# Two-layer conformer-style block with feed-forward, attention, convolution and state-space branches

A Trainium2 kernel in Tile, and a series of changes to it. Each change is traced through the code, then its result is given.

Each of the two layers runs a feed-forward block, a mixer with attention, convolution and S5 branches, and a second feed-forward block on a [128, 8, 256] activation kept in SBUF. Weights stream through the sync queue in chunks, and each chunk is split into a rounded `hi` and a remainder `lo` so that three matmuls stand for one product. `Recorder` does not issue most instructions at once: `add` records each with edges from overlapping accesses, and from every recorded user of the tile whose slot a new tile will take. `schedule` then picks instructions by estimated time and rank, and `flush` issues them in that order under `manual_schedule`. Tile places the semaphores.

## The inputs

The reference program's inputs, by name, type and shape:

~~~text
x: float32 [1, 256, 1024]
ffn1_norm: float32 [2, 1024]
ffn1_w_up: float32 [2, 1024, 5632]
ffn1_w_down: float32 [2, 2816, 1024]
mix_norm: float32 [2, 1024]
w_in: float32 [2, 1024, 5376]
b_gate: float32 [2, 3072]
s5_lambda_re: float32 [2, 16, 64]
s5_lambda_im: float32 [2, 16, 64]
s5_log_dt: float32 [2, 16]
s5_b_re: float32 [2, 16, 64, 16]
s5_b_im: float32 [2, 16, 64, 16]
s5_c_re: float32 [2, 16, 16, 64]
s5_c_im: float32 [2, 16, 16, 64]
s5_d: float32 [2, 256]
s5_w_glu: float32 [2, 256, 512]
w_br_s5: float32 [2, 256, 1024]
attn_q_gain: float32 [2, 64]
attn_k_gain: float32 [2, 64]
attn_rel_bias: float32 [2, 8, 257]
w_br_attn: float32 [2, 512, 1024]
conv_w_dw: float32 [2, 31, 256]
conv_b_dw: float32 [2, 256]
conv_ln_g: float32 [2, 256]
conv_ln_b: float32 [2, 256]
w_br_conv: float32 [2, 256, 1024]
w_out: float32 [2, 1024, 1024]
ffn2_norm: float32 [2, 1024]
ffn2_w_up: float32 [2, 1024, 5632]
ffn2_w_down: float32 [2, 2816, 1024]
~~~

## The kernel

This version passes the check below.

~~~python
from contextlib import ExitStack
import numpy as np
import concourse.bass as bass
import concourse.tile as tile
from concourse import mybir
from concourse._compat import with_exitstack
from concourse.masks import make_identity
F32 = mybir.dt.float32
F32R = mybir.dt.float32r
I32 = mybir.dt.int32
AF = mybir.ActivationFunctionType
ALU = mybir.AluOpType
AX = mybir.AxisListType
PSUM = bass.MemoryType.PSUM
L, P, T, DM, DFF = 2, 128, 256, 1024, 2816
KD, KF = DM // P, DFF // P
EPS = 1e-6
NH, HD = 8, 64
CW = 31
U0, Q0, K0, V0, Z0, G0 = 0, 2, 6, 10, 14, 18
CHT = 8
MAGIC = 12582912.0
TWO_PI = 6.283185307179586
C1 = float(np.float32(6.28125))
C2 = 4058.0 / 2097152.0
C3 = float(TWO_PI - 6.28125 - 4058.0 / 2097152.0)
LN2H = 0.693359375
LN2L = float(np.log(2.0) - 0.693359375)
LOG2E = float(1.0 / np.log(2.0))
def _cols(name, nk, cols):
    return [(name, k, c) for c in cols for k in range(nk)]
def plan():
    out = []
    for l in range(L):
        for f in ("ffn1", "ffn2"):
            o = []
            for i in range(KF):
                o += _cols(f + "_w_up", KD, (i, KF + i))
            o += _cols(f + "_w_down", KF, range(KD))
            if f == "ffn1":
                o += _cols("w_in", KD, (U0, U0 + 1))
                for c0 in (Q0, K0, V0):
                    o += [("w_in", k, c0 + c) for k in range(KD) for c in range(4)]
                o += _cols("w_in", KD, (Z0, Z0 + 2, Z0 + 1, Z0 + 3))
                o += _cols("w_in", KD, range(G0, G0 + 24))
                o += _cols("w_br_attn", 4, range(KD))
                o += _cols("w_br_conv", 2, range(KD))
                o += _cols("s5_w_glu", 2, (0, 2, 1, 3))
                o += _cols("w_br_s5", 2, range(KD))
                o += _cols("w_out", KD, range(KD))
            out += [(l,) + t for t in o]
    return out
PLAN = plan()
INDEX = {t: i for i, t in enumerate(PLAN)}
NCH = -(-len(PLAN) // CHT)
PCOLS = {}
_n = 0
for _name, _w in (("g1", 8), ("gm", 8), ("g2", 8), ("bg", 24), ("dw", 62), ("db", 2), ("lg", 2), ("lb", 2),
                  ("sd", 2), ("lre", 8), ("lim", 8), ("ldt", 8), ("qg", 1), ("kg", 1),
                  ("ct", 512)):
    PCOLS[_name] = (_n, _n + _w)
    _n += _w
NPC, NSM = _n, PCOLS["ct"][0]
TMP = dict(ev=3, th=2, sq=2, sa=1, sc=1, sz=1, mc=4, s=2, pt=1, cv=2)
BANKS = dict(mm=3, at=2, y=1, pq=1, ax=1)
class Op:
    __slots__ = ("eng", "cost", "lat", "rank", "call", "succ", "npred", "ready", "start", "seq")
def _aps(vals):
    return [v for v in vals if isinstance(v, bass.AP)]
class Engine:
    def __init__(self, rec, real, eng):
        self._r, self._real, self._e = rec, real, eng
    def __getattr__(self, name):
        fn = getattr(self._real, name)
        def call(*args, **kw):
            self._r.add(self._e, name, fn, args, kw)
        return call
class Recorder:
    def __init__(self, nc):
        self.ops, self.hist, self.rank = [], {}, 0
        self.rings, self.users, self.first = {}, {}, {}
        self.tensor = Engine(self, nc.tensor, "pe")
        self.vector = Engine(self, nc.vector, "dve")
        self.scalar = Engine(self, nc.scalar, "act")
        self.sync = Engine(self, nc.sync, "sp")
        self.gpsimd = Engine(self, nc.gpsimd, "pool")
    def tile(self, pool, tag, bufs, shape, dt, name):
        t = pool.tile(shape, dt, name=name, tag=tag, bufs=bufs)
        key = t.tensor.name
        ring = self.rings.setdefault((id(pool), tag), [])
        ring.append(key)
        if len(ring) > bufs:
            self.first[key] = ring[-1 - bufs]
        return t
    @staticmethod
    def region(ap):
        if not hasattr(ap.tensor, "tag"):
            return None
        dims = [tuple(d) for d in ap.ap]
        step = max(dims[0][0], 1)
        p0, f0 = divmod(ap.offset, step)
        if ap.space == PSUM:
            return ap.tensor.name, 0, P, 0, 1 << 30
        return ap.tensor.name, p0, p0 + dims[0][1], f0, f0 + sum(a * (n - 1) for a, n in dims[1:]) + 1
    def add(self, eng, name, fn, args, kw):
        op = Op()
        op.eng, op.call, op.rank, op.seq = eng, (fn, args, kw), self.rank, len(self.ops)
        if eng == "pe" and op.rank > 0:
            op.rank = -1
        op.succ, op.npred = [], 0
        outs = _aps([kw.get("out", args[0] if args else None), kw.get("accum_out")])
        ins = _aps(list(args[0 if "out" in kw else 1:]) + [v for k, v in kw.items() if k not in ("out", "accum_out")])
        op.cost, op.lat = self.price(eng, name, outs, ins, kw)
        preds = {}
        for aps, write in ((ins, False), (outs, True)):
            for ap in aps:
                r = self.region(ap)
                if r is None:
                    continue
                if write and r[0] in self.first:
                    for o in self.users[self.first[r[0]]]:
                        preds[o.seq] = o
                h = self.hist.setdefault(r[0], [])
                keep = []
                for e in h:
                    q, o, w = e
                    hit = o is not op and q[1] < r[2] and r[1] < q[2] and q[3] < r[4] and r[3] < q[4]
                    if hit and (write or w):
                        preds[o.seq] = o
                    if not (hit and write and q[1] >= r[1] and q[2] <= r[2] and q[3] >= r[3] and q[4] <= r[4]):
                        keep.append(e)
                keep.append((r, op, write))
                self.hist[r[0]] = keep
                self.users.setdefault(r[0], []).append(op)
        for o in preds.values():
            o.succ.append(op)
            op.npred += 1
        self.ops.append(op)
    @staticmethod
    def price(eng, name, outs, ins, kw):
        n = 1
        for d in list(outs[0].ap)[1:]:
            n *= d[1]
        if name == "dma_start":
            return (0.5, 1.8 + 2.5e-3 * n) if eng == "sp" else (1.0, 2.0 + 2.5e-3 * n)
        if eng == "pe":
            if name == "transpose":
                return 0.112, 0.2
            slow = kw["rhs"].dtype != F32R or n < 256
            return max(n / 2400.0 * (4 if slow else 1) + 0.0025, 0.03), 0.2
        if eng == "act":
            return 0.12 + n / 1200.0 + (0.1 if kw.get("accum_out") is not None else 0), 0.2
        if name == "reciprocal":
            return 0.06 + 8 * n / 960.0, 0.16
        if name == "tensor_reduce":
            n = 1
            for d in list(ins[0].ap)[1:]:
                n *= d[1]
        fast = name in ("tensor_scalar", "tensor_copy") and all(a.space != PSUM for a in outs + ins)
        scal = 0.06 if any(a.free_size() == 1 for a in ins) and n > 1 else 0
        return SLACK * (0.068 + scal + n / (1920.0 if fast else 960.0)), 0.16
    def schedule(self):
        import heapq
        engs = ("pe", "dve", "act", "sp", "pool")
        free = dict.fromkeys(engs, 0.0)
        wait = {e: [] for e in engs}
        can = {e: [] for e in engs}
        for op in self.ops:
            op.ready = 0.0
            if op.npred == 0:
                heapq.heappush(wait[op.eng], (0.0, op.seq, op))
        order = []
        left = len(self.ops)
        while left:
            best = None
            for e in engs:
                t = free[e]
                if not can[e]:
                    if not wait[e]:
                        continue
                    t = max(t, wait[e][0][0])
                if best is None or t < best[0]:
                    best = (t, e)
            t, e = best
            while wait[e] and wait[e][0][0] <= t:
                _, q, op = heapq.heappop(wait[e])
                heapq.heappush(can[e], (op.rank, q, op))
            _, q, op = heapq.heappop(can[e])
            op.start = t
            free[e] = t + op.cost
            order.append(op)
            left -= 1
            for s in op.succ:
                lat = op.lat if not (op.eng == "pe" == s.eng) else 0.0
                if s.eng == "pe" and op.eng != "pe":
                    lat += MARGIN
                s.ready = max(s.ready, t + op.cost + lat)
                s.npred -= 1
                if s.npred == 0:
                    heapq.heappush(wait[s.eng], (s.ready, s.seq, s))
        self.length = max(free.values())
        return order
    def flush(self, tc):
        with tc.manual_schedule():
            for op in self.schedule():
                fn, args, kw = op.call
                fn(*args, **kw)
MARGIN = 0.2
SLACK = 1.02
RAW = 3
RANKS = (1, 2, 3)
class Builder:
    def __init__(self, ctx, tc, x_d, w_d, p_d, s_d, b_d, out_d):
        self.tc, self.real, self.nc = tc, tc.nc, Recorder(tc.nc)
        self.x_d, self.w_d, self.p_d, self.s_d, self.b_d, self.out_d = x_d, w_d, p_d, s_d, b_d, out_d
        pool = lambda name, bufs=1, **kw: ctx.enter_context(tc.tile_pool(name=name, bufs=bufs, **kw))
        self.const = pool("const")
        self.res = pool("res")
        self.chunk = pool("chunk")
        self.big = pool("big")
        self.tp = pool("tp")
        self.sm = pool("sm", 2)
        self.ps = pool("ps", space=PSUM)
        self.chunks = {}
        self.fetched = 0
        self.uid = 0
    def nm(self, s):
        self.uid += 1
        return f"{s}_{self.uid}"
    def tile(self, pool, shape, dt, tag, bufs=1):
        return self.nc.tile(pool, tag, bufs, shape, dt, self.nm(tag))
    def tmp(self, tag, w=T):
        return self.tile(self.tp, [P, w], F32, tag, TMP[tag])
    def small(self, w, s="s", dt=F32):
        return self.tile(self.sm, [P, w], dt, f"{s}{w}", 1 if w in (8, 24) else 2)
    def bank(self, tag="mm"):
        return self.tile(self.ps, [P, 512], F32, tag, BANKS[tag])
    def rank(self, r):
        self.nc.rank = r
    def fetch(self, upto):
        nc = self.nc
        while self.fetched <= min(upto, NCH - 1):
            c = self.fetched
            n = min(CHT, len(PLAN) - c * CHT) * P
            raw = self.tile(self.chunk, [P, CHT * P], F32, "raw", RAW)
            hi = self.tile(self.chunk, [P, CHT * P], F32R, "hi", 4)
            lo = self.tile(self.chunk, [P, CHT * P], F32R, "lo", 4)
            parts = [(0, 256), (256, 1024)] if c == 0 else [(0, n)]
            for a, b in parts:
                nc.sync.dma_start(out=raw[:, a:b], in_=self.w_d[c, :, a:b])
                nc.scalar.copy(out=hi[:, a:b], in_=raw[:, a:b])
                nc.vector.tensor_tensor(out=lo[:, a:b], in0=raw[:, a:b], in1=hi[:, a:b].bitcast(F32),
                                        op=ALU.subtract)
            self.chunks[c] = (hi, lo)
            self.chunks.pop(c - 12, None)
            self.fetched += 1
    def wt(self, key, n=1):
        i = INDEX[key]
        c, o = divmod(i, CHT)
        self.fetch(c + 2)
        hi, lo = self.chunks[c]
        s = slice(o * P, (o + n) * P)
        return hi[:, s], lo[:, s]
    def prod(self, out, keys, ops, ks, start, stop):
        nc = self.nc
        for n, k in enumerate(ks):
            wh, wl = self.wt(keys + (k,) if not callable(keys) else keys(k))
            xh, xl = ops[0][:, k, :], ops[1][:, k, :]
            nc.tensor.matmul(out, lhsT=wh, rhs=xh, start=start and n == 0, stop=False)
            nc.tensor.matmul(out, lhsT=wh, rhs=xl, start=False, stop=False)
            nc.tensor.matmul(out, lhsT=wl, rhs=xh, start=False, stop=stop and n == len(ks) - 1)
    def block(self, out, l, name, c, ops, nk, lo=0, hi=None):
        hi = nk if hi is None else hi
        self.prod(out, lambda k: (l, name, k, c), ops, range(lo, hi), lo == 0, hi == nk)
    def pair(self, outs, l, name, cs, ops, nk):
        for o, c in zip(outs, cs):
            self.block(o, l, name, c, ops, nk, 0, nk - 1)
        for o, c in zip(outs, cs):
            self.block(o, l, name, c, ops, nk, nk - 1, nk)
    def rsqrt(self, v, w):
        nc = self.nc
        y = self.small(w, "y")
        t = self.small(w, "nt")
        nc.vector.tensor_scalar(out=y.bitcast(I32), in0=v.bitcast(I32), scalar1=-0.5, scalar2=float(0x5F3759DF),
                                op0=ALU.mult, op1=ALU.add)
        for _ in range(3):
            nc.vector.tensor_tensor(out=t, in0=y, in1=y, op=ALU.mult)
            nc.vector.scalar_tensor_tensor(out=t, in0=t, scalar=-0.5, in1=v, op0=ALU.mult, op1=ALU.mult)
            nc.vector.scalar_tensor_tensor(out=y, in0=t, scalar=1.5, in1=y, op0=ALU.add, op1=ALU.mult)
        return y
    def col_rsqrt(self, terms, inv_n, eps=EPS):
        nc = self.nc
        ps = self.bank("ax")
        for t in range(2):
            for n, a in enumerate(terms):
                nc.tensor.matmul(ps[:, t:t + 1], lhsT=a[:, t * P:(t + 1) * P], rhs=self.ones[:, :1],
                                 start=n == 0, stop=n == len(terms) - 1)
        v = self.small(2, "v")
        nc.vector.tensor_scalar(out=v, in0=ps[:, :2], scalar1=inv_n, scalar2=eps, op0=ALU.mult, op1=ALU.add)
        return self.rsqrt(v, 2)
    def spread(self, rc, out):
        nc = self.nc
        dg = self.tmp("sq")
        for t in range(2):
            nc.vector.tensor_scalar(out=dg[:, t * P:(t + 1) * P], in0=self.ident, scalar1=rc[:, t:t + 1],
                                    scalar2=None, op0=ALU.mult)
        ps = self.bank("ax")
        nc.tensor.matmul(ps[:, :T], lhsT=self.ones, rhs=dg, start=True, stop=True)
        nc.scalar.copy(out=out, in_=ps[:, :T])
    def norm_start(self, gname, l):
        self.acc = self.tile(self.res, [P, T], F32, "acc")
        self.xh = self.tile(self.res, [P, KD, T], F32R, "xh")
        self.xl = self.tile(self.res, [P, KD, T], F32R, "xl")
        self.g = self.par(l, gname)
    def norm_block(self, j):
        nc = self.nc
        x = self.x[:, j, :]
        g = self.g[:, j:j + 1]
        nc.scalar.activation(out=self.xh[:, j, :], in_=x, func=AF.Copy, scale=g)
        nc.vector.scalar_tensor_tensor(out=self.xl[:, j, :], in0=x, scalar=g, in1=self.xh[:, j, :].bitcast(F32),
                                       op0=ALU.mult, op1=ALU.subtract)
        if j == 0:
            nc.scalar.activation(out=self.acc, in_=x, func=AF.Square)
        else:
            sq = self.tmp("sq")
            nc.scalar.activation(out=sq, in_=x, func=AF.Square)
            nc.vector.tensor_tensor(out=self.acc, in0=self.acc, in1=sq, op=ALU.add)
    def norm_end(self):
        self.rank(-2)
        self.rc = self.col_rsqrt([self.acc], 1.0 / DM)
        self.rb = self.tile(self.res, [P, T], F32, "rb")
        self.spread(self.rc, self.rb)
        self.rank(0)
    def par(self, l, name):
        a, b = PCOLS[name]
        return self.params[l][:, a:b]
    def ffn(self, l, name, after=None, fill=()):
        nc = self.nc
        up, down = name + "_w_up", name + "_w_down"
        ops = (self.xh, self.xl)
        ah = self.tile(self.big, [P, KF, T], F32R, "A")
        al = self.tile(self.big, [P, KF, T], F32R, "B")
        fill = list(fill)
        rb = None
        for i in range(KF):
            if i == 0:
                pa, pb = self.bank(), self.bank()
                sa, sb = pa[:, :T], pb[:, T:]
                self.pair((sa, sb), l, up, (i, KF + i), ops, KD)
                self.norm_end()
                rb = self.rb
            else:
                pa = self.bank()
                sa, sb = pa[:, :T], pa[:, T:]
                self.block(sa, l, up, i, ops, KD)
                self.block(sb, l, up, KF + i, ops, KD)
            t = self.tmp("ev")
            nc.vector.tensor_tensor(out=t, in0=sa, in1=rb, op=ALU.mult)
            th = self.tmp("th")
            nc.scalar.activation(out=th, in_=t, func=AF.Tanh, scale=0.5)
            nc.vector.scalar_tensor_tensor(out=t, in0=th, scalar=1.0, in1=t, op0=ALU.add, op1=ALU.mult)
            nc.vector.tensor_tensor(out=t, in0=t, in1=sb, op=ALU.mult)
            nc.scalar.copy(out=ah[:, i, :], in_=t)
            nc.vector.tensor_tensor(out=al[:, i, :], in0=t, in1=ah[:, i, :].bitcast(F32), op=ALU.subtract)
            if i == 0:
                self.rank(4)
                for f in fill:
                    f()
                self.rank(0)
        if after is not None:
            self.norm_start(*after)
        outs = {}
        def evac(j, ps):
            t = self.tmp("ev")
            nc.vector.scalar_tensor_tensor(out=t, in0=ps, scalar=0.25, in1=rb, op0=ALU.mult, op1=ALU.mult)
            nc.vector.tensor_tensor(out=self.x[:, j, :], in0=self.x[:, j, :], in1=t, op=ALU.add)
            if after is not None:
                self.norm_block(j)
            else:
                nc.sync.dma_start(out=self.out_d[:, j, :], in_=self.x[:, j, :])
        for j in range(KD):
            ps = self.bank()
            self.block(ps[:, :T], l, down, j, (ah, al), KF)
            evac(j, ps[:, :T])
    def exp_small(self, v, w):
        nc = self.nc
        ts = nc.vector.tensor_scalar
        stt = nc.vector.scalar_tensor_tensor
        x, n, r, p, e = (self.small(w, s) for s in ("ex", "en", "er", "ep", "ee"))
        ts(out=x, in0=v, scalar1=-88.0, scalar2=88.7, op0=ALU.max, op1=ALU.min)
        ts(out=n, in0=x, scalar1=LOG2E, scalar2=MAGIC, op0=ALU.mult, op1=ALU.add)
        ts(out=n, in0=n, scalar1=MAGIC, scalar2=None, op0=ALU.subtract)
        stt(out=r, in0=n, scalar=-LN2H, in1=x, op0=ALU.mult, op1=ALU.add)
        stt(out=r, in0=n, scalar=-LN2L, in1=r, op0=ALU.mult, op1=ALU.add)
        cs = [1.0 / 40320, 1.0 / 5040, 1.0 / 720, 1.0 / 120, 1.0 / 24, 1.0 / 6, 0.5]
        ts(out=p, in0=r, scalar1=cs[0], scalar2=cs[1], op0=ALU.mult, op1=ALU.add)
        for c in cs[2:]:
            nc.vector.tensor_tensor(out=p, in0=p, in1=r, op=ALU.mult)
            ts(out=p, in0=p, scalar1=c, scalar2=None, op0=ALU.add)
        nc.vector.tensor_tensor(out=p, in0=p, in1=r, op=ALU.mult)
        nc.vector.tensor_tensor(out=p, in0=p, in1=r, op=ALU.mult)
        nc.vector.tensor_tensor(out=p, in0=p, in1=r, op=ALU.add)
        ts(out=e.bitcast(I32), in0=n, scalar1=127.0, scalar2=8388608.0, op0=ALU.add, op1=ALU.mult)
        out = self.small(w, "eo")
        stt(out=out, in0=p, scalar=1.0, in1=e, op0=ALU.add, op1=ALU.mult)
        return out
    def s5_tables(self, l):
        nc = self.nc
        ts = nc.vector.tensor_scalar
        tt = nc.vector.tensor_tensor
        stt = nc.vector.scalar_tensor_tensor
        st = self.s5 = {}
        steps = []
        def small_part():
            st["tab"] = self.tile(self.big, [P, 8, 2, T], F32, "tbl")
            st["cos"], st["sin"] = (st["tab"][:, :, r, :] for r in range(2))
            st["ct"] = self.tile(self.big, [P, 512], F32, "ct")
            nc.sync.dma_start(out=st["ct"], in_=self.p_d[l, :, NSM:])
            self.rank(0)
            bs = st["bs"] = self.tile(self.big, [P, 8, 2, P], F32R, "bs")
            for h in range(2):
                raw = self.tile(self.chunk, [P, CHT * P], F32, "raw", RAW)
                nc.sync.dma_start(out=raw[:96, :], in_=self.s_d[l, :, h * 1024:(h + 1) * 1024])
                dst = bs[:, 4 * h:4 * h + 4, :, :].rearrange("p j r m -> p (j r m)")
                nc.scalar.copy(out=dst[:96, :], in_=raw[:96, :])
                nc.vector.tensor_tensor(out=dst[64:96, :], in0=raw[64:96, :], in1=dst[64:96, :].bitcast(F32),
                                        op=ALU.subtract)
            self.rank(4)
            dt = self.exp_small(self.par(l, "ldt"), 8)
            lr = self.tile(self.res, [P, 8], F32, "lr")
            ts(out=lr, in0=self.par(l, "lre"), scalar1=-1e-4, scalar2=None, op0=ALU.min)
            th = self.small(8, "th")
            tt(out=th, in0=self.par(l, "lim"), in1=dt, op=ALU.mult)
            m = self.small(8, "m")
            tt(out=m, in0=lr, in1=dt, op=ALU.mult)
            mag = self.tile(self.res, [P, 8], F32, "mag")
            nc.vector.tensor_copy(out=mag, in_=self.exp_small(m, 8))
            n = self.small(8, "rn")
            ts(out=n, in0=th, scalar1=1.0 / TWO_PI, scalar2=MAGIC, op0=ALU.mult, op1=ALU.add)
            ts(out=n, in0=n, scalar1=MAGIC, scalar2=None, op0=ALU.subtract)
            r = self.small(8, "rr")
            stt(out=r, in0=n, scalar=-C1, in1=th, op0=ALU.mult, op1=ALU.add)
            stt(out=r, in0=n, scalar=-C2, in1=r, op0=ALU.mult, op1=ALU.add)
            stt(out=r, in0=n, scalar=-C3, in1=r, op0=ALU.mult, op1=ALU.add)
            f = self.tile(self.res, [P, 8], F32, "f")
            fh = self.tile(self.res, [P, 8], F32, "fh")
            fl = self.tile(self.res, [P, 8], F32, "fl")
            ts(out=f, in0=r, scalar1=1.0 / TWO_PI, scalar2=None, op0=ALU.mult)
            ts(out=fh, in0=f, scalar1=384.0, scalar2=None, op0=ALU.add)
            ts(out=fh, in0=fh, scalar1=384.0, scalar2=None, op0=ALU.subtract)
            tt(out=fl, in0=f, in1=fh, op=ALU.subtract)
            st.update(lr=lr, mag=mag, f=f, fh=fh, fl=fl)
        steps.append(small_part)
        def angle(j):
            w, q = self.tmp("sa", 2 * T)[:, :T], self.tmp("sc", 2 * T)[:, :T]
            ts(out=w, in0=self.iota, scalar1=st["fh"][:, j:j + 1], scalar2=None, op0=ALU.mult)
            ts(out=q, in0=self.iota, scalar1=st["f"][:, j:j + 1], scalar2=MAGIC, op0=ALU.mult, op1=ALU.add)
            stt(out=w, in0=q, scalar=MAGIC, in1=w, op0=ALU.subtract, op1=ALU.subtract)
            t = st["sin"][:, j, :]
            stt(out=t, in0=self.iota, scalar=st["fl"][:, j:j + 1], in1=w, op0=ALU.mult, op1=ALU.subtract)
            m = self.tmp("sz", 2 * T)[:, :T]
            ts(out=m, in0=t, scalar1=0.25, scalar2=-1.0, op0=ALU.is_gt, op1=ALU.mult)
            stt(out=st["cos"][:, j, :], in0=t, scalar=0.25, in1=m, op0=ALU.add, op1=ALU.add)
            ts(out=t, in0=t, scalar1=0.5, scalar2=-0.5, op0=ALU.min, op1=ALU.max)
        for j in range(8):
            steps.append(lambda j=j: angle(j))
        def sines():
            for h in range(2):
                t = st["tab"][:, 4 * h:4 * h + 4, :, :].rearrange("p j r s -> p (j r s)")
                nc.scalar.activation(out=t, in_=t, func=AF.Sin, scale=6.283185)
        steps.append(sines)
        def coefs():
            lr, li, mag = st["lr"], self.par(l, "lim"), st["mag"]
            ar, ai, den, cr, ci, t = (self.small(8, s) for s in ("ar", "ai", "den", "cr", "ci", "ct"))
            tt(out=ar, in0=st["cos"][:, :, 1:2].rearrange("p j o -> p (j o)"), in1=mag, op=ALU.mult)
            ts(out=ar, in0=ar, scalar1=1.0, scalar2=None, op0=ALU.subtract)
            tt(out=ai, in0=st["sin"][:, :, 1:2].rearrange("p j o -> p (j o)"), in1=mag, op=ALU.mult)
            tt(out=den, in0=lr, in1=lr, op=ALU.mult)
            tt(out=t, in0=li, in1=li, op=ALU.mult)
            tt(out=den, in0=den, in1=t, op=ALU.add)
            nc.vector.reciprocal(out=den, in_=den)
            tt(out=cr, in0=ar, in1=lr, op=ALU.mult)
            tt(out=t, in0=ai, in1=li, op=ALU.mult)
            tt(out=cr, in0=cr, in1=t, op=ALU.add)
            tt(out=cr, in0=cr, in1=den, op=ALU.mult)
            tt(out=ci, in0=ai, in1=lr, op=ALU.mult)
            tt(out=t, in0=ar, in1=li, op=ALU.mult)
            tt(out=ci, in0=ci, in1=t, op=ALU.subtract)
            tt(out=ci, in0=ci, in1=den, op=ALU.mult)
            c4 = st["ct"].rearrange("p (j r c) -> p j r c", j=8, r=2)
            cc = self.tile(self.res, [P, 8, 3, 32], F32, "cc")
            t2 = self.tmp("sa", 2 * T)[:, :T].rearrange("p (j c) -> p j c", j=8)
            b = lambda v: v.unsqueeze(2).broadcast_to([P, 8, 32])
            tt(out=cc[:, :, 0, :], in0=c4[:, :, 0, :], in1=b(cr), op=ALU.mult)
            tt(out=t2, in0=c4[:, :, 1, :], in1=b(ci), op=ALU.mult)
            tt(out=cc[:, :, 0, :], in0=cc[:, :, 0, :], in1=t2, op=ALU.subtract)
            ts(out=cc[:, :, 1, :], in0=cc[:, :, 0, :], scalar1=-1.0, scalar2=None, op0=ALU.mult)
            tt(out=cc[:, :, 2, :], in0=c4[:, :, 0, :], in1=b(ci), op=ALU.mult)
            tt(out=t2, in0=c4[:, :, 1, :], in1=b(cr), op=ALU.mult)
            stt(out=cc[:, :, 2, :], in0=cc[:, :, 2, :], scalar=-1.0, in1=t2, op0=ALU.mult, op1=ALU.subtract)
            st["cc"] = cc
        steps.append(coefs)
        return steps
    def mixer(self, l, after):
        nc = self.nc
        tt, ts = nc.vector.tensor_tensor, nc.vector.tensor_scalar
        stt, act = nc.vector.scalar_tensor_tensor, nc.scalar.activation
        ops = (self.xh, self.xl)
        st = self.s5
        pu = [self.bank(), self.bank()]
        self.pair([p[:, :T] for p in pu], l, "w_in", (U0, U0 + 1), ops, KD)
        self.norm_end()
        rb, rc = self.rb, self.rc
        u = self.tile(self.big, [P, 2, T], F32, "u")
        uh = self.tile(self.big, [P, 2, T], F32R, "gh")
        ul = self.tile(self.big, [P, 2, T], F32R, "gl")
        us = []
        for b in range(2):
            tt(out=u[:, b, :], in0=pu[b][:, :T], in1=rb, op=ALU.mult)
            self.split(u[:, b, :], uh[:, b, :], ul[:, b, :])
        y_ps = {}
        def s5_states(j):
            if j % 4 == 0:
                t = self.tile(self.big, [P, 4, T], F32R, "us")
                for q in range(4):
                    for n, part in enumerate((uh, ul, uh)):
                        dst, src = t[32 * n:32 * n + 32, q, :], part[32 * q:32 * q + 32, j // 4, :]
                        if j == 0:
                            nc.scalar.copy(out=dst, in_=src.bitcast(F32))
                        else:
                            nc.gpsimd.dma_start(out=dst, in_=src)
                us.append(t)
            ps = self.bank("pq")
            for r in range(2):
                nc.tensor.matmul(ps[:, r * T:(r + 1) * T], lhsT=st["bs"][:96, j, r, :], rhs=us[-1][:96, j % 4, :],
                                 start=True, stop=True)
            b3 = lambda a: a.unsqueeze(1).broadcast_to([P, 2, T])
            v3 = lambda a: a.rearrange("p (r t) -> p r t", r=2)
            tab = st["tab"][:, j, :, :]
            cosj, sinj = tab[:, 0, :], tab[:, 1, :]
            a, c = self.tmp("sa", 2 * T), self.tmp("sc", 2 * T)
            tt(out=v3(a), in0=v3(ps), in1=b3(cosj), op=ALU.mult)
            tt(out=v3(c), in0=v3(ps), in1=b3(sinj), op=ALU.mult)
            tt(out=a[:, :T], in0=a[:, :T], in1=c[:, T:], op=ALU.add)
            tt(out=a[:, T:], in0=a[:, T:], in1=c[:, :T], op=ALU.subtract)
            z = self.tmp("sz", 2 * T)
            for r in range(2):
                nc.vector.tensor_tensor_scan(out=z[:, r * T:(r + 1) * T],
                                             data0=st["mag"][:, j:j + 1].broadcast_to([P, T]),
                                             data1=a[:, r * T:(r + 1) * T], initial=0.0, op0=ALU.mult, op1=ALU.add)
            mc = self.tmp("mc", 2 * T)
            tt(out=v3(mc), in0=v3(z), in1=b3(cosj), op=ALU.mult)
            tt(out=tab, in0=v3(z), in1=b3(sinj), op=ALU.mult)
            mcs.append(mc)
            if j % 4 == 3:
                b = j // 4
                if b == 0:
                    y_ps[0] = self.bank("y")
                cc = st["cc"]
                for n, (w, i) in enumerate(((0, 0), (2, 1), (1, 1), (2, 0))):
                    for q in range(4):
                        jj = 4 * b + q
                        rhs = (mcs[jj][:, i * T:(i + 1) * T] if n < 2 else st["tab"][:, jj, i, :])
                        nc.tensor.matmul(y_ps[0][32 * q:32 * q + 32, b * T:(b + 1) * T], lhsT=cc[:, jj, w, :], rhs=rhs,
                                         start=n == 0, stop=n == 3, tile_position=(0, 32 * q))
        mcs = []
        ge = {}
        def s5_gelu(b):
            y = self.tmp("sa", 2 * T)[:, :T]
            stt(out=y, in0=u[:, b, :], scalar=self.par(l, "sd")[:, b:b + 1], in1=y_ps[0][:, b * T:(b + 1) * T],
                op0=ALU.mult, op1=ALU.add)
            t = self.tmp("sc", 2 * T)[:, :T]
            act(out=t, in_=y, func=AF.Square)
            ts(out=t, in0=t, scalar1=0.044715, scalar2=1.0, op0=ALU.mult, op1=ALU.add)
            tt(out=t, in0=t, in1=y, op=ALU.mult)
            act(out=t, in_=t, func=AF.Tanh, scale=0.7978845608028654)
            stt(out=y, in0=t, scalar=1.0, in1=y, op0=ALU.add, op1=ALU.mult)
            if not ge:
                ge["h"] = self.tile(self.big, [P, 2, T], F32R, "gh")
                ge["l"] = self.tile(self.big, [P, 2, T], F32R, "gl")
            self.split(y, ge["h"][:, b, :], ge["l"][:, b, :])
        vn = self.tile(self.big, [P, 2, 512], F32, "vn")
        qkT, nats = {}, {}
        bias = self.tile(self.big, [P, NH * 384 + 2048], F32, "B")
        nc.sync.dma_start(out=bias[:, :NH * 384], in_=self.b_d[l])
        for n, (c0, what) in enumerate(((Q0, "q"), (K0, "k"), (V0, "v"))):
            ps = [self.bank("mm" if what == "k" else "at") for _ in range(2)]
            for k in range(KD):
                wh, wl = self.wt((l, "w_in", k, c0), 4)
                for t in range(2):
                    s = slice(t * P, (t + 1) * P)
                    ah, al = self.xh[:, k, s], self.xl[:, k, s]
                    nc.tensor.matmul(ps[t], lhsT=ah, rhs=wh, start=k == 0, stop=False)
                    nc.tensor.matmul(ps[t], lhsT=ah, rhs=wl, start=False, stop=False)
                    nc.tensor.matmul(ps[t], lhsT=al, rhs=wh, start=False, stop=k == KD - 1)
            if what == "v":
                for t in range(2):
                    act(out=vn[:, t, :], in_=ps[t], func=AF.Copy, scale=rc[:, t:t + 1])
                continue
            nat = self.tile(self.big, [P, 2, 512], F32, "nat", 2)
            for t in range(2):
                act(out=nat[:, t, :], in_=ps[t], func=AF.Copy, scale=rc[:, t:t + 1])
            nats[what] = nat
        for k in range(KD):
            t = self.tmp("ev")
            stt(out=t, in0=self.x[:, k, :], scalar=self.g[:, k:k + 1], in1=rb, op0=ALU.mult, op1=ALU.mult)
            self.split(t, self.xh[:, k, :], self.xl[:, k, :])
        hp = self.tile(self.big, [P, 2, CW - 1 + T], F32, "hp")
        nc.vector.memset(hp[:, :, :CW - 1], 0.0)
        for b in range(2):
            ps = (self.bank(), self.bank())
            self.pair((ps[0][:, :T], ps[1][:, :T]), l, "w_in", (Z0 + b, Z0 + 2 + b), ops, KD)
            th = self.tmp("th")
            act(out=th, in_=ps[1][:, :T], func=AF.Tanh, scale=0.5)
            stt(out=hp[:, b, CW - 1:], in0=th, scalar=1.0, in1=ps[0][:, :T], op0=ALU.add, op1=ALU.mult)
        dw = self.par(l, "dw")
        db = self.small(2, "db")
        ts(out=db, in0=self.par(l, "db"), scalar1=2.0, scalar2=None, op0=ALU.mult)
        cv = self.tile(self.big, [P, 2, T], F32, "cv")
        ch = self.tile(self.big, [P, 2, T], F32R, "ch")
        cl = self.tile(self.big, [P, 2, T], F32R, "cl")
        def conv_taps(a, b):
            for i in range(a, b):
                for q in range(2):
                    w = dw[:, q * CW + i:q * CW + i + 1]
                    if i == 0:
                        ts(out=cv[:, q, :], in0=hp[:, q, :T], scalar1=w, scalar2=db[:, q:q + 1],
                           op0=ALU.mult, op1=ALU.add)
                    else:
                        stt(out=cv[:, q, :], in0=hp[:, q, i:i + T], scalar=w, in1=cv[:, q, :],
                            op0=ALU.mult, op1=ALU.add)
        def conv_norm():
            ps = self.bank("ax")
            for q in range(2):
                nc.tensor.matmul(ps[:, :T], lhsT=self.ones, rhs=cv[:, q, :], start=q == 0, stop=q == 1)
            sq = []
            for q in range(2):
                stt(out=cv[:, q, :], in0=ps[:, :T], scalar=-1.0 / 256, in1=cv[:, q, :], op0=ALU.mult, op1=ALU.add)
                s = self.tmp("cv")
                act(out=s, in_=cv[:, q, :], func=AF.Square)
                sq.append(s)
            r = self.col_rsqrt(sq, 1.0 / 256, 4.0 * EPS)
            rl = self.tmp("cv")
            self.spread(r, rl)
            hg = self.small(4, "hg")
            ts(out=hg[:, :2], in0=self.par(l, "lg"), scalar1=0.5, scalar2=None, op0=ALU.mult)
            ts(out=hg[:, 2:], in0=self.par(l, "lb"), scalar1=0.5, scalar2=None, op0=ALU.mult)
            for q in range(2):
                tt(out=cv[:, q, :], in0=cv[:, q, :], in1=rl, op=ALU.mult)
            for q in range(2):
                th, v = self.tmp("cv"), self.tmp("cv")
                act(out=th, in_=cv[:, q, :], func=AF.Tanh, scale=hg[:, q:q + 1], bias=hg[:, 2 + q:3 + q])
                ts(out=v, in0=cv[:, q, :], scalar1=self.par(l, "lg")[:, q:q + 1],
                   scalar2=self.par(l, "lb")[:, q:q + 1], op0=ALU.mult, op1=ALU.add)
                stt(out=v, in0=th, scalar=1.0, in1=v, op0=ALU.add, op1=ALU.mult)
                self.split(v, ch[:, q, :], cl[:, q, :])
        self.rank(1)
        for what in "qk":
            nat = nats[what]
            ss = self.small(16, "ss")
            for t in range(2):
                sq = self.tmp("sa", 2 * T)
                act(out=sq, in_=nat[:, t, :], func=AF.Square)
                nc.vector.tensor_reduce(out=ss[:, t * 8:(t + 1) * 8], in_=sq.rearrange("p (h d) -> p h d", h=NH),
                                        axis=AX.X, op=ALU.add)
            ts(out=ss, in0=ss, scalar1=1.0 / HD, scalar2=EPS, op0=ALU.mult, op1=ALU.add)
            r = self.rsqrt(ss, 16)
            for t in range(2):
                n3 = nat[:, t, :].rearrange("p (h d) -> p h d", h=NH)
                tt(out=n3, in0=n3, in1=r[:, t * 8:(t + 1) * 8].unsqueeze(2).broadcast_to([P, NH, HD]), op=ALU.mult)
            base = NH * 384 + 1024 * (what == "k")
            tr = bias[:, base:base + 1024].rearrange("p (h t) -> p h t", h=4)
            gain = self.par(l, what + "g")
            if what == "q":
                g8 = self.small(1, "g8")
                ts(out=g8, in0=gain, scalar1=HD ** -0.5, scalar2=None, op0=ALU.mult)
                gain = g8
            for hp2 in range(2):
                pst = self.bank("at")
                for a in range(4):
                    h, t = 2 * hp2 + a // 2, a % 2
                    nc.tensor.transpose(pst[:, a * P:(a + 1) * P], nat[:, t, h * P:(h + 1) * P], self.ident)
                act(out=tr[:, 2 * hp2:2 * hp2 + 2, :].rearrange("p h t -> p (h t)"), in_=pst, func=AF.Copy,
                    scale=gain)
            qkT[what] = tr
        self.rank(0)
        ath = self.tile(self.big, [P, 4, T], F32R, "nat", 2)
        atl = self.tile(self.big, [P, 4, T], F32R, "nat", 2)
        o_ps = {}
        def head(h):
            hp2, r0 = h // 2, 64 * (h % 2)
            q, k = qkT["q"], qkT["k"]
            ps = self.bank("at")
            for c, (o, w) in enumerate(((0, 128), (128, 256))):
                nc.tensor.matmul(ps[:, o:o + w], lhsT=q[r0:r0 + 64, hp2, c * P:(c + 1) * P],
                                 rhs=k[r0:r0 + 64, hp2, :w], start=True, stop=True, tile_position=(r0, 0))
            s = self.tmp("s", 3 * P)
            mx, sm = self.small(2, "mx"), self.small(2, "sm")
            for c, (o, w) in enumerate(((0, 128), (128, 256))):
                nc.vector.tensor_tensor_reduce(out=s[:, o:o + w], in0=ps[:, o:o + w],
                                               in1=bias[:, h * 384 + o:h * 384 + o + w], scale=1.0, scalar=-3.0e38,
                                               op0=ALU.add, op1=ALU.max, accum_out=mx[:, c:c + 1])
            ts(out=mx, in0=mx, scalar1=-1.0, scalar2=None, op0=ALU.mult)
            for c, (o, w) in enumerate(((0, 128), (128, 256))):
                act(out=s[:, o:o + w], in_=s[:, o:o + w], func=AF.Exp, bias=mx[:, c:c + 1],
                    accum_out=sm[:, c:c + 1])
            nc.vector.reciprocal(out=sm, in_=sm)
            for c, (o, w) in enumerate(((0, 128), (128, 256))):
                act(out=s[:, o:o + w], in_=s[:, o:o + w], func=AF.Copy, scale=sm[:, c:c + 1])
            pst = self.bank("at")
            for i in range(3):
                nc.tensor.transpose(pst[:, i * P:(i + 1) * P], s[:, i * P:(i + 1) * P], self.ident)
            pt = self.tmp("pt", 3 * P)
            act(out=pt, in_=pst[:, :384], func=AF.Copy)
            if h % 2 == 0:
                o_ps[0] = self.bank("ax")
            o = o_ps[0]
            vs = slice(h * HD, (h + 1) * HD)
            nc.tensor.matmul(o[r0:r0 + 64, :P], lhsT=vn[:, 0, vs], rhs=pt[:, :P], start=True, stop=True,
                             tile_position=(0, r0))
            for t in range(2):
                nc.tensor.matmul(o[r0:r0 + 64, P:T], lhsT=vn[:, t, vs], rhs=pt[:, (1 + t) * P:(2 + t) * P],
                                 start=t == 0, stop=t == 1, tile_position=(0, r0))
            if h % 2 == 1:
                self.split(o[:, :T], ath[:, hp2, :], atl[:, hp2, :])
        gth = self.tile(self.big, [P, 24, T], F32, "A")
        hb = self.small(24, "hb")
        ts(out=hb, in0=self.par(l, "bg"), scalar1=0.5, scalar2=None, op0=ALU.mult)
        self.rank(RANKS[0])
        for h in range(NH):
            head(h)
        self.rank(RANKS[1])
        conv_taps(0, CW)
        conv_norm()
        self.rank(RANKS[2])
        for j in range(8):
            s5_states(j)
        for b in range(2):
            s5_gelu(b)
        self.rank(0)
        for b in range(24):
            ps = self.bank()
            self.block(ps[:, :T], l, "w_in", G0 + b, ops, KD)
            act(out=gth[:, b, :], in_=ps[:, :T], func=AF.Tanh, scale=0.5, bias=hb[:, b:b + 1])
        mg = self.tile(self.big, [P, KD, T], F32, "B")
        for j in range(KD):
            ps = self.bank()
            self.block(ps[:, :T], l, "w_br_attn", j, (ath, atl), 4)
            stt(out=mg[:, j, :], in0=gth[:, 8 + j, :], scalar=1.0, in1=ps[:, :T], op0=ALU.add, op1=ALU.mult)
        for j in range(KD):
            ps = self.bank()
            self.block(ps[:, :T], l, "w_br_conv", j, (ch, cl), 2)
            t = self.tmp("ev")
            stt(out=t, in0=gth[:, 16 + j, :], scalar=1.0, in1=ps[:, :T], op0=ALU.add, op1=ALU.mult)
            stt(out=mg[:, j, :], in0=t, scalar=0.5, in1=mg[:, j, :], op0=ALU.mult, op1=ALU.add)
        sh = self.tile(self.big, [P, 2, T], F32R, "ch")
        sl = self.tile(self.big, [P, 2, T], F32R, "cl")
        for b in range(2):
            ps = self.bank()
            self.block(ps[:, :T], l, "s5_w_glu", b, (ge["h"], ge["l"]), 2)
            self.block(ps[:, T:], l, "s5_w_glu", 2 + b, (ge["h"], ge["l"]), 2)
            t = self.tmp("ev")
            act(out=t, in_=ps[:, T:], func=AF.Tanh, scale=0.25)
            stt(out=t, in0=t, scalar=1.0, in1=ps[:, :T], op0=ALU.add, op1=ALU.mult)
            self.split(t, sh[:, b, :], sl[:, b, :])
        m2 = self.tile(self.big, [P, 2, KD, T], F32R, "tbl")
        mh, ml = m2[:, 0, :, :], m2[:, 1, :, :]
        for j in range(KD):
            ps = self.bank()
            self.block(ps[:, :T], l, "w_br_s5", j, (sh, sl), 2)
            t = self.tmp("ev")
            stt(out=t, in0=gth[:, j, :], scalar=1.0, in1=ps[:, :T], op0=ALU.add, op1=ALU.mult)
            stt(out=t, in0=t, scalar=0.25, in1=mg[:, j, :], op0=ALU.mult, op1=ALU.add)
            self.split(t, mh[:, j, :], ml[:, j, :])
        self.norm_start(*after)
        def evac(j, ps):
            stt(out=self.x[:, j, :], in0=ps, scalar=0.5, in1=self.x[:, j, :], op0=ALU.mult, op1=ALU.add)
            self.norm_block(j)
        p2 = [self.bank(), self.bank()]
        self.pair([p[:, :T] for p in p2], l, "w_out", (0, 1), (mh, ml), KD)
        for j in range(2):
            evac(j, p2[j][:, :T])
        for j in range(2, KD):
            ps = self.bank()
            self.block(ps[:, :T], l, "w_out", j, (mh, ml), KD)
            evac(j, ps[:, :T])
    def split(self, src, hi, lo):
        self.nc.scalar.copy(out=hi, in_=src)
        self.nc.vector.tensor_tensor(out=lo, in0=src, in1=hi.bitcast(F32), op=ALU.subtract)
    def build(self):
        nc = self.nc
        self.params = []
        for l in range(L):
            p = self.const.tile([P, NSM], F32, name=f"par{l}", tag=f"par{l}")
            self.params.append(p)
        nc.sync.dma_start(out=self.params[0], in_=self.p_d[0, :, :NSM])
        self.x = self.res.tile([P, KD, T], F32, name="x")
        for j0, j1 in ((0, 1), (1, 2), (2, 4), (4, 8)):
            nc.sync.dma_start(out=self.x[:, j0:j1, :], in_=self.x_d[:, j0:j1, :])
            if j0 == 0:
                self.fetch(0)
        nc.sync.dma_start(out=self.params[1], in_=self.p_d[1, :, :NSM])
        self.ident = self.const.tile([P, P], F32, name="ident")
        make_identity(self.real, self.ident)
        self.ones = self.const.tile([P, P], F32, name="ones")
        self.real.gpsimd.memset(self.ones, 1.0)
        self.iota = self.const.tile([P, T], F32, name="iota")
        self.real.gpsimd.iota(self.iota, pattern=[[1, T]], base=0, channel_multiplier=0,
                       allow_small_or_imprecise_dtypes=True)
        self.norm_start("g1", 0)
        for j in range(KD):
            self.norm_block(j)
        for l in range(L):
            self.ffn(l, "ffn1", ("gm", l), self.s5_tables(l))
            self.mixer(l, ("g2", l))
            self.ffn(l, "ffn2", ("g1", l + 1) if l + 1 < L else None)
        self.nc.flush(self.tc)
@with_exitstack
def kernel_body(ctx: ExitStack, tc: tile.TileContext, x_d, w_d, p_d, s_d, b_d, out_d):
    Builder(ctx, tc, x_d, w_d, p_d, s_d, b_d, out_d).build()
def layout(inputs):
    inp = {n: np.asarray(a) for n, a in inputs.items()}
    x = np.ascontiguousarray(inp["x"].reshape(T, KD, P).transpose(2, 1, 0))
    w = np.zeros((NCH, P, CHT * P), np.float32)
    for i, (l, name, k, c) in enumerate(PLAN):
        n, o = divmod(i, CHT)
        w[n, :, o * P:(o + 1) * P] = inp[name][l, k * P:(k + 1) * P, c * P:(c + 1) * P]
    p = np.zeros((L, P, NPC), np.float32)
    sb = np.zeros((L, 3, 2, 16, 8, 2, 2, 64), np.float32)
    for l in range(L):
        def put(name, a):
            a0, b0 = PCOLS[name]
            p[l, :, a0:b0] = a.reshape(P, b0 - a0)
        col = lambda a: a.reshape(-1, P).T
        put("g1", col(inp["ffn1_norm"][l]))
        put("gm", col(inp["mix_norm"][l]))
        put("g2", col(inp["ffn2_norm"][l]))
        put("bg", col(inp["b_gate"][l]))
        put("dw", inp["conv_w_dw"][l].reshape(CW, 2, P).transpose(2, 1, 0))
        put("db", col(inp["conv_b_dw"][l]))
        put("lg", col(inp["conv_ln_g"][l]))
        put("lb", col(inp["conv_ln_b"][l]))
        put("sd", col(inp["s5_d"][l]))
        put("lre", col(inp["s5_lambda_re"][l].reshape(-1)))
        put("lim", col(inp["s5_lambda_im"][l].reshape(-1)))
        put("ldt", col(np.repeat(inp["s5_log_dt"][l], 64)))
        put("qg", np.tile(inp["attn_q_gain"][l], 2))
        put("kg", np.tile(inp["attn_k_gain"][l], 2))
        ct = np.zeros((2, 64, 8, 2, 2, 16), np.float32)
        for j in range(8):
            for g in range(2):
                for r, (bn, cn) in enumerate((("s5_b_re", "s5_c_re"), ("s5_b_im", "s5_c_im"))):
                    sb[l, :, g, :, j, r, g, :] = inp[bn][l, 2 * j + g].T
                    ct[g, :, j, r, g, :] = inp[cn][l, 2 * j + g].T
        put("ct", ct)
    q = np.arange(T)[:, None]
    k = np.arange(T)[None, :]
    rel = np.clip(q - k, -128, 128) + 128
    full = inp["attn_rel_bias"][:, :, rel]
    full = np.where((k // 64 > q // 64)[None, None], np.float32(-1e30), full)
    b = np.concatenate([full[:, :, :P, :P], full[:, :, P:, :]], axis=-1).transpose(0, 2, 1, 3)
    b = np.ascontiguousarray(b.reshape(L, P, NH * 384), dtype=np.float32)
    return {"in_x": x, "in_w": w, "in_p": p, "in_s": sb.reshape(L, 96, 2048), "in_b": b}
def build_program():
    import concourse.bacc as _bacc
    nc = _bacc.Bacc("TRN2", target_bir_lowering=False, num_devices=1)
    shapes = (("in_x", (P, KD, T)), ("in_w", (NCH, P, CHT * P)), ("in_p", (L, P, NPC)), ("in_s", (L, 96, 2048)),
              ("in_b", (L, P, NH * 384)))
    args = [nc.dram_tensor(n, s, F32, kind="ExternalInput").ap() for n, s in shapes]
    args.append(nc.dram_tensor("out_x", (P, KD, T), F32, kind="ExternalOutput").ap())
    with tile.TileContext(nc) as tc:
        kernel_body(tc, *args)
    return nc
def kernel(**inputs):
    from concourse.bass_utils import run_bass_kernel_spmd as _run
    arrays = layout(inputs)
    nc = build_program()
    r = _run(nc, [arrays], core_ids=[0])
    y = r.results[0]["out_x"]
    return np.ascontiguousarray(y.transpose(2, 1, 0)).reshape(1, T, DM)
~~~

## The check

Each version is built for the chip and then run in the instruction-level simulator with its race detector on. The run must end, and the outputs must be finite and agree with the reference within bounds. A version can fail by a data race (a PSUM bank conflict among them), a semaphore race, a deadlock, NaN or inf, wrong values, a read of memory that it has not written, or a refusal by the build. The simulator fills memory that was never written with NaN and refuses most reads of bytes that still belong to an earlier tile. Tile gives a tile its slot at its first write; tiles of one tag take their slots in the order in which the code first writes them, while other ready work may be reordered; a deadlock over slots is found when the kernel is built.

## Change 1, to the kernel above

~~~diff
--- before.py
+++ after.py
@@ -142,14 +142,14 @@
         for d in list(outs[0].ap)[1:]:
             n *= d[1]
         if name == "dma_start":
-            return (0.5, 1.8 + 2.5e-3 * n) if eng == "sp" else (1.0, 2.0 + 2.5e-3 * n)
+            return (0.06, 2.2 + 2.5e-3 * n) if eng != "act" else (0.1, 2.2 + 2.5e-3 * n)
         if eng == "pe":
             if name == "transpose":
                 return 0.112, 0.2
             slow = kw["rhs"].dtype != F32R or n < 256
             return max(n / 2400.0 * (4 if slow else 1) + 0.0025, 0.03), 0.2
         if eng == "act":
-            return 0.12 + n / 1200.0 + (0.1 if kw.get("accum_out") is not None else 0), 0.2
+            return 0.19 + n / 1200.0 + (0.1 if kw.get("accum_out") is not None else 0), 0.2
         if name == "reciprocal":
             return 0.06 + 8 * n / 960.0, 0.16
         if name == "tensor_reduce":
@@ -158,7 +158,7 @@
                 n *= d[1]
         fast = name in ("tensor_scalar", "tensor_copy") and all(a.space != PSUM for a in outs + ins)
         scal = 0.06 if any(a.free_size() == 1 for a in ins) and n > 1 else 0
-        return SLACK * (0.068 + scal + n / (1920.0 if fast else 960.0)), 0.16
+        return 0.062 + scal + n / (1920.0 if fast else 960.0), 0.16
     def schedule(self):
         import heapq
         engs = ("pe", "dve", "act", "sp", "pool")
@@ -206,7 +206,6 @@
                 fn, args, kw = op.call
                 fn(*args, **kw)
 MARGIN = 0.2
-SLACK = 1.02
 RAW = 3
 RANKS = (1, 2, 3)
 class Builder:
@@ -524,11 +523,7 @@
                 t = self.tile(self.big, [P, 4, T], F32R, "us")
                 for q in range(4):
                     for n, part in enumerate((uh, ul, uh)):
-                        dst, src = t[32 * n:32 * n + 32, q, :], part[32 * q:32 * q + 32, j // 4, :]
-                        if j == 0:
-                            nc.scalar.copy(out=dst, in_=src.bitcast(F32))
-                        else:
-                            nc.gpsimd.dma_start(out=dst, in_=src)
+                        nc.gpsimd.dma_start(out=t[32 * n:32 * n + 32, q, :], in_=part[32 * q:32 * q + 32, j // 4, :])
                 us.append(t)
             ps = self.bank("pq")
             for r in range(2):
@@ -624,7 +619,7 @@
                 for q in range(2):
                     w = dw[:, q * CW + i:q * CW + i + 1]
                     if i == 0:
-                        ts(out=cv[:, q, :], in0=hp[:, q, :T], scalar1=w, scalar2=db[:, q:q + 1],
+                        ts(out=cv[:, q, :], in0=hp[:, q, :T], scalar1=w, scalar2=self.par(l, "db")[:, q:q + 1],
                            op0=ALU.mult, op1=ALU.add)
                     else:
                         stt(out=cv[:, q, :], in0=hp[:, q, i:i + T], scalar=w, in1=cv[:, q, :],
@@ -639,7 +634,7 @@
                 s = self.tmp("cv")
                 act(out=s, in_=cv[:, q, :], func=AF.Square)
                 sq.append(s)
-            r = self.col_rsqrt(sq, 1.0 / 256, 4.0 * EPS)
+            r = self.col_rsqrt(sq, 1.0 / 256)
             rl = self.tmp("cv")
             self.spread(r, rl)
             hg = self.small(4, "hg")
~~~

The change replaces cost constants in `price`, drops `SLACK`, fills every `us` tile by `nc.gpsimd.dma_start`, and passes `conv_taps` the stored `db` and `col_rsqrt` the default `eps`. Two things are to be checked: whether each `us` slice is filled from finished `uh` and `ul` before the `bs` matmul reads it, and whether the bias and epsilon match the scale at which `hp` enters the convolution.

`split` writes `uh[:, b, :]` on the scalar engine and `ul[:, b, :]` on the vector engine. Each DMA into `us` reads 32 partitions of one of them, and `add` compares partition and column ranges, so it follows that write. The matmul reads `us[-1][:96, j % 4, :]`, which overlaps three 32-partition DMA writes and gets an edge from each. Every slice is filled before it is read.

`th` is tanh(z/2), and `hp` receives `(th + 1)` times the other half, which is twice the gated value. The 31 taps therefore sum to twice the convolution. The tile `db` holds twice the bias, but `scalar2=self.par(l, "db")[:, q:q + 1]` adds it once, so `cv` is 2(conv + b/2). `conv_norm` subtracts the mean over 256 channels and divides by a spread. The factor 2 cancels, but each channel's missing half bias stays and passes through `w_br_conv` into `x` in both layers.

The default `eps` is a second fault: a variance at scale 4 gets a quarter of its epsilon. It acts after the bias has already entered `cv`, and changes only the common divisor. The conv branch computes another function.

Verdict: it gives wrong values.

Result: the version gave wrong values.

~~~text
output 0 (1, 256, 1024): relative error 2.141e-02 (under 2e-2 is asked for); farthest at (0, 3, 862): -17.539684295654297 for -12.0380277633667
~~~

## Change 2, to the kernel above

~~~diff
--- before.py
+++ after.py
@@ -142,14 +142,14 @@
         for d in list(outs[0].ap)[1:]:
             n *= d[1]
         if name == "dma_start":
-            return (0.5, 1.8 + 2.5e-3 * n) if eng == "sp" else (1.0, 2.0 + 2.5e-3 * n)
+            return (0.06, 2.2 + 2.5e-3 * n) if eng != "act" else (0.1, 2.2 + 2.5e-3 * n)
         if eng == "pe":
             if name == "transpose":
                 return 0.112, 0.2
             slow = kw["rhs"].dtype != F32R or n < 256
             return max(n / 2400.0 * (4 if slow else 1) + 0.0025, 0.03), 0.2
         if eng == "act":
-            return 0.12 + n / 1200.0 + (0.1 if kw.get("accum_out") is not None else 0), 0.2
+            return 0.19 + n / 1200.0 + (0.1 if kw.get("accum_out") is not None else 0), 0.2
         if name == "reciprocal":
             return 0.06 + 8 * n / 960.0, 0.16
         if name == "tensor_reduce":
@@ -158,7 +158,7 @@
                 n *= d[1]
         fast = name in ("tensor_scalar", "tensor_copy") and all(a.space != PSUM for a in outs + ins)
         scal = 0.06 if any(a.free_size() == 1 for a in ins) and n > 1 else 0
-        return SLACK * (0.068 + scal + n / (1920.0 if fast else 960.0)), 0.16
+        return 0.062 + scal + n / (1920.0 if fast else 960.0), 0.16
     def schedule(self):
         import heapq
         engs = ("pe", "dve", "act", "sp", "pool")
@@ -206,7 +206,6 @@
                 fn, args, kw = op.call
                 fn(*args, **kw)
 MARGIN = 0.2
-SLACK = 1.02
 RAW = 3
 RANKS = (1, 2, 3)
 class Builder:
@@ -524,11 +523,7 @@
                 t = self.tile(self.big, [P, 4, T], F32R, "us")
                 for q in range(4):
                     for n, part in enumerate((uh, ul, uh)):
-                        dst, src = t[32 * n:32 * n + 32, q, :], part[32 * q:32 * q + 32, j // 4, :]
-                        if j == 0:
-                            nc.scalar.copy(out=dst, in_=src.bitcast(F32))
-                        else:
-                            nc.gpsimd.dma_start(out=dst, in_=src)
+                        nc.gpsimd.dma_start(out=t[32 * n:32 * n + 32, q, :], in_=part[32 * q:32 * q + 32, j // 4, :])
                 us.append(t)
             ps = self.bank("pq")
             for r in range(2):
~~~

The change replaces the DMA, scalar and vector cost constants in `price`, removes `SLACK`, and fills the first `us` tile by `nc.gpsimd.dma_start` as well. Two things are to be checked: whether the order that `schedule` emits under the new prices lets every tile get its slot, and whether the DMAs into `us` follow the writes of `uh` and `ul` and precede the matmuls that read them.

`add` gives each write to a tile edges from all users of `ring[-1 - bufs]`, recorded in `self.first`. Tile n of a tag therefore waits for tile n − `bufs`, and each class of indices modulo `bufs` has at most one live tile, so `bufs` slots suffice. Prices do not enter these edges. `schedule` pushes an instruction only when `npred` is 0, and its successors only after it joins `order`, so any prices give an order that respects every edge. Each write finds its slot free.

`split` writes `uh` and `ul` for one column range, and each DMA reads 32 of their partitions in that range, so `region` overlaps and the DMA follows. The matmul reads partitions 0 to 95 of one `q` and follows three DMAs. The second `us` tile, with one buffer, waits for the four matmul pairs of the first. The later `gh` and `gl` tiles wait for all readers of `uh` and `ul`.

Both sides of the copy are `F32R`. The Trainium skill's DMA page counts that as a cast and gives casts to GpSimd, which issues these DMAs.

Verdict: it passes the check.

Result: the version passed the check.

## Change 3, to the kernel above

~~~diff
--- before.py
+++ after.py
@@ -118,7 +118,7 @@
                 if r is None:
                     continue
                 if write and r[0] in self.first:
-                    for o in self.users[self.first[r[0]]]:
+                    for o in self.users.get(self.first[r[0]], ()):
                         preds[o.seq] = o
                 h = self.hist.setdefault(r[0], [])
                 keep = []
@@ -147,7 +147,8 @@
             if name == "transpose":
                 return 0.112, 0.2
             slow = kw["rhs"].dtype != F32R or n < 256
-            return max(n / 2400.0 * (4 if slow else 1) + 0.0025, 0.03), 0.2
+            rows = outs[0].partition_size()
+            return max(n / 2400.0 * (4 * rows / P if slow else 1) + 0.0025, 0.03), 0.2
         if eng == "act":
             return 0.12 + n / 1200.0 + (0.1 if kw.get("accum_out") is not None else 0), 0.2
         if name == "reciprocal":
@@ -193,7 +194,7 @@
             for s in op.succ:
                 lat = op.lat if not (op.eng == "pe" == s.eng) else 0.0
                 if s.eng == "pe" and op.eng != "pe":
-                    lat += MARGIN
+                    lat += MARGIN if s.rank >= 0 else AUX_MARGIN
                 s.ready = max(s.ready, t + op.cost + lat)
                 s.npred -= 1
                 if s.npred == 0:
@@ -205,8 +206,9 @@
             for op in self.schedule():
                 fn, args, kw = op.call
                 fn(*args, **kw)
-MARGIN = 0.2
+MARGIN, AUX_MARGIN = 0.2, 0.5
 SLACK = 1.02
+WARM = 5
 RAW = 3
 RANKS = (1, 2, 3)
 class Builder:
~~~

The change makes the `users` lookup default to empty, scales the slow matmul price by output partitions, gives negative-rank matmuls `AUX_MARGIN`, and defines `WARM`. Two things are to be checked: whether the empty default in `add` drops no dependency on a tile that instructions use, and whether the order that `schedule` emits under the new prices and margin lets every tile get its slot.

`self.users` gains a key at a tile's first recorded access, and `self.first` names the tile whose slot is being taken over. In the passing kernel a missing key would raise `KeyError` while recording. Recording follows the Python order of the builder, and neither `price` nor the margins change which accesses it makes. Every lookup therefore finds its key, the empty default is never taken, and no edge is lost.

`rows` leaves a 128-row matmul's price as it was, halves the factor 4 to 2 for the 64-row attention outputs, and brings it to 1 for the 32-row `y` outputs. `AUX_MARGIN` raises the margin in the ready time of `pe` instructions of rank −1 and −2 from 0.2 to 0.5 after a producer on another engine. `schedule` uses both only to choose among instructions whose `npred` is 0. Edges from all users of tile n − `bufs` to each write of tile n remain, so at most `bufs` tiles of a tag are live at any point of `order`.

`WARM` is read by no line. The new order still honours every data and slot edge.

Verdict: it passes the check.

Result: the version passed the check.

## Change 4, on top of change 2

~~~diff
--- before.py
+++ after.py
@@ -523,7 +523,7 @@
                 t = self.tile(self.big, [P, 4, T], F32R, "us")
                 for q in range(4):
                     for n, part in enumerate((uh, ul, uh)):
-                        nc.gpsimd.dma_start(out=t[32 * n:32 * n + 32, q, :], in_=part[32 * q:32 * q + 32, j // 4, :])
+                        nc.sync.dma_start(out=t[32 * n:32 * n + 32, q, :], in_=part[32 * q:32 * q + 32, j // 4, :])
                 us.append(t)
             ps = self.bank("pq")
             for r in range(2):
~~~

The change issues the copies from `uh` and `ul` into the `us` tiles on `nc.sync` instead of `nc.gpsimd`. Two things are to be checked: whether a DMA with an `F32R` source and an `F32R` destination is one that the sync queue can issue, and whether these copies and the weight loads in `fetch` can share that queue without either waiting on the other in a cycle.

`uh` and `ul` are allocated with dtype `F32R` under the tags `gh` and `gl`, and the `us` tile is `F32R` too. The line `nc.sync.dma_start(out=t[32 * n:32 * n + 32, q, :], in_=part[32 * q:32 * q + 32, j // 4, :])` passes both without a `bitcast`. The Trainium skill's page on DMA says that a float32r source is read as float32, so a float32r destination always casts, and that a cast during DMA needs the software descriptor path on GpSimd. The sync queue is on the hardware path. That page also says the restriction is enforced at build time.

`Engine` only records the call, so nothing objects there. `flush` later calls the real `dma_start`, and the first copy, from `uh` into partitions 0 to 31 of `us`, is the one refused. The loads in `fetch` differ: `raw` and `w_d` are both `F32`, so they cast nothing.

As for the shared queue, `schedule` emits an instruction only after all its predecessors, so weight loads and `us` copies form no circle in that order. The build stops before any queue runs.

Verdict: the build refuses it.

Result: the version was refused by the build.

~~~text
ValueError: only gpsimd can initiate dmas that cast (dtypes that differ, or float32r to float32r), but attempted to cast in_=AP(tensor=Tile(name='gh_391_478', shape=VecI64([128, 2, 256]), dtype=dt.float32r, base_partition=0, manual_sbuf_range=None, manual_base_name=None, donated_from=None), offset=0, ap=[[512, 32], [1, 256]], const_val=None, runtime_checks=(), dep_tracking_offset=None) to out=AP(tensor=Tile(name='us_556_643', shape=VecI64([128, 4, 256]), dtype=dt.float32r, base_partition=0, manual_sbuf_range=None, manual_base_name=None, donated_from=None), offset=0, ap=[[1024, 32], [1, 256]], const_val=None, runtime_checks=(), dep_tracking_offset=None)
  line 867, in build_program: kernel_body(tc, *args)
  line 815, in kernel_body: Builder(ctx, tc, x_d, w_d, p_d, s_d, b_d, out_d).build()
[cut]
~~~
